# A change to a kernel

A Trainium2 kernel in raw Bass. Each change is traced through the code before it is run; then its result is given, and at the end why.

## The inputs

From the reference program:

~~~python
D_MODEL = 1024
BATCH = 1
SEQ = 512
DEPTH = 1
DEC_BATCH = 8
DEC_SEQ = 4
PAST_LEN = 4096
PAGE_SIZE = 128
HEAD_DIM = 64
NSA_HEADS = 8
NSA_KV_GROUPS = 2
NSA_REP = NSA_HEADS // NSA_KV_GROUPS
NSA_N_BRANCH = 3
CMP_BLOCK = 32
CMP_STRIDE = 16
CMP_SPAN = CMP_BLOCK // CMP_STRIDE
CMP_HIDDEN = 128
SEL_BLOCK = 64
N_SEL = 16
NSA_WINDOW = 512
BLOCKS_PER_PAGE = PAGE_SIZE // SEL_BLOCK
DIL_CONFIGS = ((128, 1), (512, 4), (2048, 16))
N_DIL_GROUPS = 3
DIL_HEADS = 8
SGU_CHUNK = 128
SGU_GROUPS = 8
SGU_WIDTH = SGU_GROUPS * HEAD_DIM
D_FF = 4 * D_MODEL
N_BRANCHES = 3
NSA_Q_W = NSA_HEADS * HEAD_DIM
NSA_KV_W = NSA_KV_GROUPS * HEAD_DIM
DIL_W = DIL_HEADS * HEAD_DIM
COL_SPLITS = (NSA_Q_W, 2 * NSA_N_BRANCH * NSA_KV_W, NSA_N_BRANCH * NSA_HEADS, 3 * N_DIL_GROUPS * DIL_W, 2 * SGU_WIDTH, N_BRANCHES * D_MODEL)
D_IN = sum(COL_SPLITS)
SPLIT_POINTS = tuple(int(c) for c in np.cumsum(COL_SPLITS)[:-1])
BLOCK_Q = 128
SEL_Q_BLOCK = 32
FORCED_SCORE = 1e4
RMS_EPS = 1e-6
~~~

The reference program's inputs, by name, type and shape:

~~~text
x_prompt: float32 [1, 512, 1024]
x_sample: float32 [8, 4, 1024]
cache_cmp_kv: float32 [320, 1, 128, 2, 2, 64]
cache_sel_kv: float32 [320, 1, 128, 2, 2, 64]
cache_win_kv: float32 [8, 1, 512, 2, 2, 64]
cache_dil1_kv: float32 [8, 1, 128, 2, 8, 64]
cache_dil2_kv: float32 [8, 1, 512, 2, 8, 64]
cache_dil3_kv: float32 [8, 1, 2048, 2, 8, 64]
page_table: int32 [8, 32]
norm_mix_g: float32 [1, 1024]
w_in: float32 [1, 1024, 10008]
cmp_pe: float32 [1, 2, 32, 64]
cmp_w1: float32 [1, 2, 2048, 128]
cmp_b1: float32 [1, 2, 128]
cmp_w2: float32 [1, 2, 128, 64]
sgu_ln_g: float32 [1, 512]
sgu_ln_b: float32 [1, 512]
sgu_w: float32 [1, 8, 128, 128]
sgu_b: float32 [1, 8, 128]
w_branch_a: float32 [1, 512, 1024]
w_branch_b: float32 [1, 512, 1024]
w_branch_c: float32 [1, 512, 1024]
w_out: float32 [1, 1024, 1024]
norm_mlp_g: float32 [1, 1024]
w_up: float32 [1, 1024, 4096]
w_down: float32 [1, 4096, 1024]
norm_final_g: float32 [1024]
~~~

## The kernel

This version passes the check below. Parts that the changes do not touch are left out, as marked.

~~~python
from contextlib import ExitStack
import numpy as np
import concourse.bass as bass
from concourse import mybir
F32 = mybir.dt.float32
I32 = mybir.dt.int32
ALU = mybir.AluOpType
ACT = mybir.ActivationFunctionType
AX = mybir.AxisListType
P = 128
D = 1024
KD = D // P
SEQ = 512
B = 8
S = 4
NS = B * S
# ... lines 17 to 29 left out
JJ = 8
HID = 128
# ... lines 32 to 42 left out
UNIT = KD * P
# ... lines 44 to 49 left out
C_MC = C_HEAD
C_M4 = C_MC + 512
C_M16 = C_M4 + 512
# ... lines 53 to 56 left out
C_END = C_TRI + P
# ... lines 58 to 67 left out
def shape_constants():
# ... lines 69 to 73 left out
    for at, d in ((C_MC, 1), (C_M4, 4), (C_M16, 16)):
# ... lines 75 to 123 left out
def weight_stream(w_in, w_a, w_b, w_c, w_out, w_up, w_down):
    w = np.zeros((N_UNITS, P, UNIT), np.float32)
# ... lines 126 to 139 left out
    for i in range(4):
        w[U_V + i] = v[:, 2 * i:2 * i + 2].reshape(P, UNIT)
# ... lines 142 to 147 left out
    for f in range(12):
# ... lines 149 to 152 left out
        w[U_BR + f] = np.concatenate([cols(br[f % 3], c) for c in two], 1).reshape(P, UNIT)
    for j in range(8):
        w[U_OUT + j] = cols(w_out, P * j + np.arange(P))[:, [0, 2, 4, 6, 1, 3, 5, 7]].reshape(P, UNIT)
    for j in range(32):
        unit(U_UP + j, w_up, P * j + np.arange(P))
    for j in range(8):
        m = cols(w_down, P * j + np.arange(P))
        for q in range(4):
            k = 8 * q + np.array([0, 2, 4, 6, 1, 3, 5, 7])
            w[U_DN + 8 * (j // 2) + 2 * q + j % 2] = m[:, k].reshape(P, UNIT)
    return w
def sample_caches(cmp, sel, win, dil):
    n = len(cmp)
    out = {
        "cmp_pages": cmp.reshape(n, 4, 2, JJ, 2, 2, G, DH).transpose(0, 5, 4, 7, 2, 6, 3, 1
# ... lines 168 to 183 left out
class Chain:
    def __init__(self, eng, sem):
        self.eng, self.sem, self.n, self.base, self.per = eng, sem, 0, 0, 0
    def on(self, eng):
        self.eng = eng
# ... lines 189 to 196 left out
    def wait(self):
        at = self.base + self.n
        hold(self.eng, self.sem, at)
# ... lines 200 to 207 left out
def hold(eng, sem, value):
    if not isinstance(value, int):
        eng.wait_ge(*MET)
    eng.wait_ge(sem, value)
def trunk(nc, t):
    ctx = ExitStack()
    with ctx:
        def sb(name, shape, stack=ctx, dt=F32):
            return stack.enter_context(nc.sbuf_tensor(name, shape, dt))
        def sem(name):
            return ctx.enter_context(nc.semaphore(name))
        banks = [ctx.enter_context(nc.psum_tensor(f"bank{i}", [P, 512], F32)) for i in range(8)]
        con = sb("con", [P, C_END])
# ... lines 221 to 228 left out
        qkS = sb("qkS", [P, 4, 9, NS])
        bgate = sb("bgate", [P, 2, 3])
        ident = con[:, C_ID:C_ID + P]
        ones = con[:, C_ONE:C_ONE + P]
# ... lines 233 to 246 left out
        def bulk_copies(eng, n):
            for name, b in bulk[sent["n"]:sent["n"] + n]:
# ... lines 249 to 251 left out
                if sent["n"] and sent["n"] % 2 == 0:
                    eng.wait_ge(sm["bulk_done"], 16 * sent["n"])
                m = {"dil3": 73, "dil2": 16, "dil1": 4, "win": 4}[name]
                eng.dma_start(
# ... lines 256 to 266 left out
        def unit_landed(eng, u, turn=0, per=0):
            hold(eng, w_landed[u % RING], turn * (per // RING * 16) + 16 * (u // RING + 1))
# ... lines 269 to 274 left out
        w1 = sb("w1", [P, 2, 16, HID], pc)
# ... lines 276 to 287 left out
        wr = sb("wring", [P, RING, UNIT], pR)
# ... lines 289 to 321 left out
        s_gexp = sem("gate_tanh")
        s_gate = sem("gate_ready")
        s_uo = sem("u_ready")
        s_vz = sem("v_bank_ready")
        s_vz_read = sem("v_rows_scaled")
        s_gel0 = sem("v_rows_squared")
        s_xg = sem("input_weighted")
        s_rr = sem("deviations_turned")
        s_gel1 = sem("gelu_square")
        s_gel2 = sem("gelu_inner")
        s_gel3 = sem("gelu_tanh")
        s_ln = sem("ln_centred")
        s_lnv = sem("ln_squares_summed")
        s_std = sem("ln_deviation")
        s_v_ready = sem("v_ready")
        s_ws = sem("spatial_weights_ready")
        s_mix = sem("mixed_ready")
        s_rows = sem("gate_rows_landed")
        s_scr = sem("scratch_written")
        s_sgl = sem("sgu_landed")
        s_cw = sem("cmp_weights_landed")
        s_stat = sem("rows_written")
        def squares_pe(pe, k):
            pe.wait_ge(sm["sq_ready"], k + 1)
            for hf in range(2):
                last = pe.matmul(banks[hf][:, 0:HT], ones, sq(k)[:, HT * hf:HT * hf + HT],
                                 start=(k == 0), stop=(k == KD - 1))
            if k == KD - 1:
                last.then_inc(sm["ss_ready"], 1)
        ROWS = (NI,) + tuple(range(NI))
        def rows_of(i):
            return P if i < NI else NS
        def v_bank(i):
            return banks[4 + i] if i < NI else banks[3]
        def v_product(pe, i, k):
            m = rows_of(i)
            return pe.matmul(v_bank(i)[0:m, :], xT[:, k, i * P:i * P + m],
                             ring_slot(wr, U_V + k // 2)[:, (k % 2) * 512:(k % 2) * 512 + 512],
                             start=(k == 0), stop=(k == KD - 1))
        def t_tile(pe, wr, u, n, turn=0, per=0, m=P):
            unit_landed(pe, u, turn, per)
            w = ring_slot(wr, u)
            for k in range(KD):
                pe.matmul(banks[n % 2][0:m, 0:HT], w[:, k * P:k * P + m], hT[:, k, 0:HT],
                          start=(k == 0), stop=(k == KD - 1))
            for k in range(KD):
                last = pe.matmul(banks[2 + n % 2][0:m, 0:HT], w[:, k * P:k * P + m],
                                 hT[:, k, HT:NT], start=(k == 0), stop=(k == KD - 1))
            return last
        def mix_bank(n):
            return banks[(1, 4, 5, 0)[n]]
        CHUNKS = 4 * B
        CHUNKS_FIRST = 4
        NBLOCKS = 32
        cx_even = (wr[:, 2:4, :].rearrange("p u n -> p (u n)"), row[:, 0:2 * UNIT])
# ... lines 377 to 382 stand in the diff
            eng.wait_ge(s_xl[c % 2 if c // 2 % 2 == 0 else 2], 256 * (c // 4 + 1))
        def page_of(page, v):
            return t["cmp_pages"][bass.ds(page, 1), v, :, :].rearrange("o p n -> (o p) n")
        def load_even(sp, q, v):
            for i in range(16):
                if i % 8 == 0:
                    pages = page_numbers(mybir.EngineType.SP, q // 2 * PAGES + 16 * (q % 2) + i, 8)
                sp.dma_start(cx_even[v][:, P * i:P * i + P], page_of(pages[i % 8], v)
                             ).then_inc(s_xl[v], 16)
        def load_odd(sp, q):
            for i in range(16):
                if i % 8 == 0:
                    pages = page_numbers(mybir.EngineType.SP, q // 2 * PAGES + 16 * (q % 2) + i, 8)
                sp.dma_start(cx_odd[:, :, P * i:P * i + P],
                             t["cmp_pages"][bass.ds(pages[i % 8], 1), :, :, :].rearrange(
                                 "o v p n -> p (o v) n")).then_inc(s_xl[2], 16)
        with nc.Block() as block:
            @block.sync
            def _(sp):
                sp.dma_start(con[:, 0:C_HEAD], t["con"][:, 0:C_HEAD]).then_inc(sm["const_landed"], 16)
                sp.dma_start(norm_g[:, :, :], t["norm_g"]).then_inc(sm["const_landed"], 16)
                for k in range(KD):
                    sp.dma_start(xT[:, k, :], t["xT"][:, k, :]).then_inc(x_landed[k], 16)
                    if k in (0, 3):
                        load_units(sp, wr, k // 3, 1)
                load_units(sp, wr, 2, RING - 2)
                sp.dma_start(con[:, C_HEAD:C_M4], t["con"][:, C_HEAD:C_M4]).then_inc(s_sgl, 16)
                sp.dma_start(con[:, C_M1:], t["con"][:, C_M1:]).then_inc(s_sgl, 16)
                sp.dma_start(row[:, R_SGU:], t["row"][:, R_SGU:]).then_inc(s_sgl, 16)
                sp.dma_start(ln_gb[:, 0, :], t["ln_g"].to_broadcast([P, 512])
                             ).then_inc(s_sgl, 16)
                sp.dma_start(ln_gb[:, 1, :], t["ln_b"].to_broadcast([P, 512])
                             ).then_inc(s_sgl, 16)
                sp.dma_start(wsT[:, :, :], t["wsT"]).then_inc(s_sgl, 16)
                sp.dma_start(ws4[:, :, :], t["ws4"]).then_inc(s_sgl, 16)
                for hh in range(2):
                    sp.dma_start(bs[hh * DH:hh * DH + DH, :, :],
                                 t["bs"][hh:hh + 1].to_broadcast([DH, 4, P + NS])).then_inc(s_sgl, 16)
                sp.dma_start(pt[:, :], t["page_table"]).then_inc(s_sgl, 16)
                load_units(sp, wr, RING, U_DIL - RING)
                sp.dma_start(w1[:, :, :, :], t["w1"]).then_inc(s_cw, 16)
                sp.dma_start(w2[:, :, :], t["w2"]).then_inc(s_cw, 16)
                sp.dma_start(pe_t[:, :, :], t["pe_t"]).then_inc(s_cw, 16)
                sp.dma_start(b1[:, :], t["b1"]).then_inc(s_cw, 16)
                sp.wait_ge(s_ws, 1)
                sp.wait_ge(sm["w_used"], 16)
                load_even(sp, 0, 0)
                sp.wait_ge(s_t_read, 14)
                sp.wait_ge(s_t_readS, 10)
                sp.dma_start(t["kvT"], kvT[:, :, :]).then_inc(sm["out_done"], 16)
                sp.dma_start(t["kvS"], kvS[:, :, :]).then_inc(sm["out_done"], 16)
                load_even(sp, 0, 1)
                sp.wait_ge(s_v_ready, NI + 1)
                sp.dma_start(t["sgu_v"], vn[0:NS, NI, :]).then_inc(sm["out_done"], 16)
                sp.wait_ge(s_tr_read, 4)
                for g in range(G):
                    sp.dma_start(t["scr_gate"][:, g].rearrange("b s r c -> b s (r c)"),
                                 gate_s[:, 12 * g:12 * g + 12]).then_inc(s_scr, 16)
                sp.dma_start(t["scr_v"], newn[:, 0:2, :]).then_inc(s_scr, 16)
            @block.gpsimd
# ... lines 443 to 448 stand in the diff
                for k in range(KD):
                    act.wait_ge(x_landed[k], 16)
                    act.activation(sq(k), xT[:, k, :], ACT.Square).then_inc(sm["sq_ready"], 1)
                act.wait_ge(sm["const_landed"], 32)
                act.wait_ge(sm["ss_ready"], 1)
                for hf in range(2):
                    last = act.activation(rstd[:, HT * hf:HT * hf + HT], banks[hf][:, 0:HT], ACT.Sqrt,
                                          scale=1.0 / D, bias=con[:, C_EPS:C_EPS + 1])
                last.then_inc(sm["std_ready"], 1)
                def a_half(n):
                    act.wait_ge(sm["w_used"], n + 5)
                    dst = qaT[:, n, :] if n < 4 else kvT[:, n - 8, :]
                    act.activation(dst[:, 0:HT], banks[n % 2][:, 0:HT], ACT.Copy).then_inc(s_t_read, 1)
                for i, at in enumerate(ROWS):
                    m = rows_of(at)
                    act.wait_ge(s_vz_read, i + 1)
                    if i:
                        act.wait_ge(s_lnv, i)
                    act.activation(tmp[0:m, 0:512], vn[0:m, at, :], ACT.Square).then_inc(s_gel0, 1)
                    act.wait_ge(s_gel2, i + 1)
                    act.activation(tmp2[0:m, 0:512], tmp2[0:m, 0:512], ACT.Tanh,
                                   scale=GELU_C).then_inc(s_gel3, 1)
                    act.wait_ge(s_ln, i + 1)
                    act.activation(tmp[0:m, 0:512], vn[0:m, at, :], ACT.Square,
                                   accum_out=var[0:m, at:at + 1]).then_inc(s_lnv, 1)
                    if i >= 2:
                        a_half(i - 2)
                a_half(3)
                for n in range(4):
                    act.wait_ge(sm["w_used"], 9 + n)
                    if n:
                        act.wait_ge(s_uo, n)
                    else:
                        act.wait_ge(s_lnv, NI + 1)
                    bP, bS = banks[n % 2], banks[2 + n % 2]
                    act.activation(uT[:, n, 0:HT], bP[:, 0:HT], ACT.Copy)
                    act.activation(uT[:, n, HT:NT], bS[:, 0:HT], ACT.Copy)
                    act.activation(tmp[:, 0:HT], bP[:, 0:HT], ACT.Square)
                    act.activation(tmp[:, HT:NT], bS[:, 0:HT], ACT.Square).then_inc(s_t_read, 1)
                    act.wait_ge(s_gel2, 6 + n)
                    act.activation(tmp2[:, :], tmp2[:, :], ACT.Tanh, scale=GELU_C).then_inc(s_gel3, 1)
                act.activation(var[:, :], var[:, :], ACT.Sqrt, scale=1.0 / 512,
                               bias=con[:, C_EPS + 1:C_EPS + 2]).then_inc(s_std, 1)
                for n in range(8, 14):
                    a_half(n)
                act.wait_ge(sm["w_used"], 19)
                act.activation(gate_t[:, 0:HT], banks[0][0:24, 0:HT], ACT.Tanh, scale=0.5)
                act.activation(gate_t[:, HT:NT], banks[2][0:24, 0:HT], ACT.Tanh,
                               scale=0.5).then_inc(s_t_read, 1)
            @block.vector
            def _(dve):
                ch = dve_chain.on(dve)
                dve.wait_ge(sm["const_landed"], 32)
                ch.count(dve.memset(var[:, :], 1.0))
                for k in range(KD):
# ... lines 504 to 532 left out
                for i, at in enumerate(ROWS):
# ... lines 534 to 550 left out
                    dve.tensor_scalar(v, v, mean[0:m, 0:1], None, ALU.subtract).then_inc(s_ln, 1)
# ... lines 552 to 572 left out
                for h in range(8):
                    dve.tensor_tensor(wsT[:, h, :], wsT[:, h, :], con[:, C_TRI:C_TRI + P], ALU.mult)
# ... lines 575 to 658 left out
                        last = pe.transpose(banks[6 + j][:, i * P:i * P + P],
                                            kvT[:, kv, i * P:i * P + P], ident)
                last.then_inc(s_tr_ready, 1)
                pe.wait_ge(s_ws, 1)
                pe.wait_ge(s_v_ready, NI + 1)
                for n in range(4):
                    if n == 3:
                        pe.wait_ge(s_t_read, 15)
                        pe.wait_ge(s_tr_read, 2)
                        for j, kv in enumerate((3, 5, 4, 5)):
                            pe.transpose(banks[6][0:NS, j * P:j * P + P], kvS[:, kv, :], ident)
                        pe.wait_ge(s_gate, 1)
                        for i in range(NI + 1):
                            m = rows_of(i)
                            last = pe.transpose(banks[7][0:m, i * 24:i * 24 + 24],
                                                gate_t[:, i * P:i * P + m], ident[0:24, 0:24])
                        last.then_inc(s_tr_ready, 1)
                    for c in range(NI + 1):
                        m = rows_of(c)
                        for hh in range(2):
                            h = 2 * n + hh
                            r = slice(hh * DH, hh * DH + DH)
                            dst = mix_bank(n)[r, c * P:c * P + P] if c < NI \
                                else banks[3][r, n * NS:n * NS + NS]
                            w = wsT[:, h, :] if c < NI else ws4[:, h, :]
                            last = pe.matmul(dst, vn[0:m, c, h * DH:h * DH + DH], w, start=True,
                                             stop=True)
                    last.then_inc(s_mix, 1)
        p1.close()
        s_bias = sem("cmp_bias_ready")
        s_cx = sem("cmp_rows_ready")
        s_hid = sem("cmp_hidden_summed")
        s_c1 = sem("cmp_first_half")
        s_c2 = sem("cmp_joined")
        s_c3 = sem("cmp_square")
        s_c4 = sem("cmp_inner")
        s_c5 = sem("cmp_tanh")
        s_c6 = sem("cmp_gelu")
        s_ck = sem("cmp_kv_summed")
        s_ckr = sem("cmp_kv_ready")
        s_sc = sem("scores_ready")
        s_sread = sem("scores_read")
        s_mx = sem("maxima_ready")
        s_exp = sem("exp_ready")
        s_prob = sem("probs_ready")
        s_tp = sem("group_ready")
        s_ptc = sem("group_copied")
        p2 = ExitStack()
        SEGP = SEQ // 16
        cxp = sb("cxp", [P, 2, JJ, 2 * SEGP + 2], p2)
        hidp = sb("hidp", [HID, 2, G, SEGP], p2)
        sqp = sb("sqp", [HID, 2, G, SEGP], p2)
        kcP = sb("kcP", [P, NC_P], p2)
        vcP = sb("vcP", [NC_P, P], p2)
        hid = sb("hid", [HID, 2, 2, G, NSEG + 2], p2)
# ... lines 714 to 721 stand in the diff
        s_hs = sem("cmp_hidden_squared")
        s_hi = sem("cmp_hidden_inner")
        s_ht = sem("cmp_hidden_tanh")
        s_ho = sem("cmp_hidden_ready")
        def hidden_pe(pe, kv):
            if kv:
                pe.wait_ge(s_c2, 1)
            for hf in range(2):
                for jj in range(JJ):
                    last = pe.matmul(banks[4 + hf][:, 0:2 * SEGP + 2], w1[:, kv, 8 * hf + jj, :],
                                     cxp[:, kv, jj, :], start=(jj == 0), stop=(jj == JJ - 1))
            last.then_inc(s_hid, 1)
        def second_pe(pe):
            pe.wait_ge(s_c6, 2)
            for g in range(G):
                pe.matmul(banks[4][g * DH:g * DH + DH, 0:NC_P], w2[:, 0, :], hidp[:, 0, g, 0:NC_P],
                          start=True, stop=True)
            for g in range(G):
                last = pe.matmul(banks[5][0:NC_P, g * DH:g * DH + DH], hidp[:, 1, g, 0:NC_P],
                                 w2[:, 1, :], start=True, stop=True)
            last.then_inc(s_ck, 1)
        def bias_dve(dve, ch, kv):
            dve.wait_ge(s_hid, kv + 1)
            x = bias[:, kv:kv + 1]
            ch.link(dve.tensor_tensor(x, banks[4][:, 2 * SEGP:2 * SEGP + 1], b1[:, kv:kv + 1],
                                      ALU.add))
            dve.tensor_tensor(x, x, banks[5][:, 2 * SEGP + 1:2 * SEGP + 2],
                              ALU.add).then_inc(s_bias, 1)
        def hidden_act(act, kv):
            act.wait_ge(s_bias, kv + 1)
            act.activation(hidp[:, kv, :, :],
                           banks[4][:, 0:2 * SEGP].rearrange("p (g s) -> p g s", g=G),
                           ACT.Identity, bias=bias[:, kv:kv + 1]).then_inc(s_c1, 1)
            act.wait_ge(s_c2, kv + 1)
            act.activation(sqp[:, kv, :, 0:NC_P], hidp[:, kv, :, 0:NC_P], ACT.Square).then_inc(s_c3, 1)
        def tanh_act(act, kv):
            act.wait_ge(s_c4, kv + 1)
            x = sqp[:, kv, :, 0:NC_P]
            act.activation(x, x, ACT.Tanh, scale=GELU_C * GELU_A).then_inc(s_c5, 1)
        def join_dve(dve, kv):
            dve.wait_ge(s_c1, kv + 1)
            h = hidp[:, kv, :, 0:NC_P]
            dve.tensor_tensor(h, h, banks[5][:, 0:2 * SEGP].rearrange(
                "p (g s) -> p g s", g=G)[:, :, 1:SEGP], ALU.add).then_inc(s_c2, 1)
        def inner_dve(dve, kv):
            h, q = hidp[:, kv, :, 0:NC_P], sqp[:, kv, :, 0:NC_P]
            dve.wait_ge(s_c3, kv + 1)
            dve.scalar_tensor_tensor(out=q, in0=q, scalar=1.0 / GELU_A, in1=h, op0=ALU.add,
                                     op1=ALU.mult).then_inc(s_c4, 1)
        def outer_dve(dve, kv):
            h, q = hidp[:, kv, :, 0:NC_P], sqp[:, kv, :, 0:NC_P]
            dve.wait_ge(s_c5, kv + 1)
            dve.scalar_tensor_tensor(out=h, in0=q, scalar=1.0, in1=h, op0=ALU.add,
                                     op1=ALU.mult).then_inc(s_c6, 1)
        PAIRS = [(r, i) for i in range(NI - 1, -1, -1) for r in range(R)]
        def pair(n):
            r, i = PAIRS[n]
            return r, i, P * (i + 1)
        FIRST_GROUP2 = [0]
        for n in range(len(PAIRS)):
            FIRST_GROUP2 += [FIRST_GROUP2[-1] + PAIRS[n][1] + 3 + (n % 2 == 1)]
        GROUPS2 = FIRST_GROUP2[-1]
        def projects(n, last):
            return n % 2 == 1 and (n == len(PAIRS) - 1) == last
        def group2_at(n, kind, k=0):
            if kind == "project":
                return FIRST_GROUP2[n + 1] - 1 if projects(n, True) else FIRST_GROUP2[n]
            return FIRST_GROUP2[n] + projects(n, False) + {"flip": k, "sum": PAIRS[n][1] + 2}[kind]
        def group2_free_pe(pe, n):
            if n >= 2:
                pe.wait_ge(s_ptc, n - 1)
        def tiles2(n):
            return att[:, 2560 * (n % 2):2560 * (n % 2) + 2560].rearrange("p (h c) -> p h c", h=2)
        flat_b = obT[:, :, :].rearrange("p t q -> p (t q)")
        flipped = [flat_b[:, 0:1024], flat_b[:, 1024:2048]]
        flipped_c = [att[:, 5120:5248], att[:, 5248:5376]]
        class Parts:
            def __init__(self):
                self.n, self.left = 0, 3 * CHUNKS_FIRST
            def step(self):
                self.left = min(6, 3 * CHUNKS - self.n)
            def take(self, n=None):
                n = self.left if n is None else min(n, self.left)
# ... lines 805 to 823 stand in the diff
                kv = c % 2
                if part == 0:
                    chunk_landed(pe, c)
# ... lines 827 to 834 stand in the diff
                for jj in range(JJ):
                    w, rows = ((w1[:, kv, jj, :], x[:, :, 1, :, jj, :]),
                               (w1[:, kv, JJ + jj, :], x[:, :, 0, :, jj, :]),
                               (w_diff[kv][:, P * jj:P * jj + P], d[:, :, :, jj, :]))[part]
                    last = pe.matmul(
                        banks[6 + c % 2][:, P * part:P * part + P].rearrange(
                            "p (g a m) -> p g a m", g=G, m=4),
                        w, rows.rearrange("p a g m -> p g a m"), start=(jj == 0), stop=(jj == JJ - 1))
                if part == 2:
                    last.then_inc(s_x, 1)
        def chunk_blocks(c, shift):
            b, h, kv = c // 4, c // 2 % 2, c % 2
            at = 1 + P * h - shift
            return hid[:, b % 2, kv, :, at:at + P].rearrange("p g (m e) -> p g m e", e=2)
        def chunk_product(c, part):
            return banks[6 + c % 2][:, P * part:P * part + P].rearrange("p (g m) -> p g m", g=G)
        def both(x):
            return x.unsqueeze(3).to_broadcast([P, G, 64, 2])
        def parts_act(act, parts):
            for n in parts:
                c = n // 3
                if n % 3 < 2:
                    continue
                b = c // 4
                act.wait_ge(s_x, c + 1)
                if c % 4 == 0 and b >= 2:
                    act.wait_ge(s_tp, group2_at(2 * b - 3, "project") + 1)
                act.activation(chunk_blocks(c, 0), both(chunk_product(c, 0)), ACT.Identity,
                               bias=bias[:, c % 2:c % 2 + 1]).then_inc(s_xe, 1)
        def parts_dve(dve, ch, parts):
            for n in parts:
                c = n // 3
                if n % 3 < 2:
                    continue
                dve.wait_ge(s_xe, c + 1)
                even = chunk_blocks(c, 0)[:, :, :, 0]
# ... lines 871 to 876 stand in the diff
            if b or kv:
                act.wait_ge(s_ho, 2 * b + kv)
            act.activation(hsq[:, :, 0:NC_S], hid[:, b % 2, kv, :, 1:1 + NC_S],
                           ACT.Square).then_inc(s_hs, 1)
        def inner_unit_dve(dve, n, kv):
            b = n // 2
            q = hsq[:, :, 0:NC_S]
            dve.wait_ge(s_hs, 2 * b + kv + 1)
            dve.scalar_tensor_tensor(out=q, in0=q, scalar=1.0 / GELU_A,
                                     in1=hid[:, b % 2, kv, :, 1:1 + NC_S],
                                     op0=ALU.add, op1=ALU.mult).then_inc(s_hi, 1)
        def tanh_unit_act(act, n, kv):
            b = n // 2
            act.wait_ge(s_hi, 2 * b + kv + 1)
            act.activation(hsq[:, :, 0:NC_S], hsq[:, :, 0:NC_S], ACT.Tanh,
                           scale=GELU_C * GELU_A).then_inc(s_ht, 1)
        def outer_unit_dve(dve, n, kv):
            b = n // 2
            h = hid[:, b % 2, kv, :, 1:1 + NC_S]
            dve.wait_ge(s_ht, 2 * b + kv + 1)
            dve.scalar_tensor_tensor(out=h, in0=hsq[:, :, 0:NC_S], scalar=1.0, in1=h, op0=ALU.add,
                                     op1=ALU.mult).then_inc(s_ho, 1)
        def project_pe(pe, n):
            b, at = n // 2, group2_at(n, "project")
            bank = banks[4 + at % 2]
            pe.wait_ge(s_ho, 2 * b + 2)
            group2_free_pe(pe, at)
            h = hid[:, b % 2]
            for g in range(G):
                pe.matmul(bank[g * DH:g * DH + DH, 0:NC_S], w2[:, 0, :], h[:, 0, g, 1:1 + NC_S],
                          start=True, stop=True)
            for c, m in enumerate((P, NC_S - P)):
                for g in range(G):
                    to = 256 + c * P + g * DH
                    last = pe.matmul(bank[0:m, to:to + DH], h[:, 1, g, 1 + c * P:1 + c * P + m],
                                     w2[:, 1, :], start=True, stop=True)
            last.then_inc(s_tp, 1)
        def project_act(act, n):
            b, at = n // 2, group2_at(n, "project")
            bank = banks[4 + at % 2]
            act.wait_ge(s_tp, at + 1)
            act.activation(kc[:, b, 0:NC_S], bank[:, 0:NC_S], ACT.Copy, scale=0.5)
            act.activation(vc[:, b, 0, :], bank[:, 256:256 + P], ACT.Copy, scale=0.5)
            act.activation(vc[0:P - 1, b, 1, :], bank[0:P - 1, 256 + P:512], ACT.Copy,
                           scale=0.5).then_inc(s_ptc, 1)
        def scores2_ab_pe(pe, n):
            r, i, w = pair(n)
            if n:
                pe.wait_ge(s_sread, 2 * n)
            for m, kv in ((0, 2), (2, 4)):
                for hh in range(2):
                    p = slice(hh * DH, hh * DH + DH)
                    last = pe.matmul(banks[m + hh][:, 0:w], qaT[p, r, i * P:i * P + P], kvT[p, kv, 0:w],
                                     start=True, stop=True)
            last.then_inc(s_sc, 1)
# ... lines 932 to 999 left out
        def mask2_ab_dve(dve, ch, n):
            r, i, w = pair(n)
            T = tiles2(n)
            causal = con[:, C_MC + 384 - P * i:C_MC + 512]
# ... lines 1004 to 1010 left out
        def max2_dve(dve, ch, n):
# ... lines 1012 to 1018 left out
            mask = con[:, C_CMP + 32 * i:C_CMP + 32 * i + NC_P]
# ... lines 1020 to 1026 left out
            ch.wait()
            ch.link(dve.tensor_reduce(m[:, :, 0], T[:, :, 2 * w:2 * w + NC_P], AX.X, ALU.max))
            dve.tensor_scalar(att_m[:, n % 2, :], att_m[:, n % 2, :], -SCALE, None,
                              ALU.mult).then_inc(s_mx, 2)
        def exp2_act(act, n):
            r, i, w = pair(n)
            T = tiles2(n)
            act.wait_ge(s_mx, 2 * n + 2)
            for hh in range(2):
                for k, (at, c) in enumerate(((2 * w, NC_P), (0, w), (w, w))):
                    x = T[:, hh, at:at + c]
                    last = act.activation(x, x, ACT.Exp, scale=SCALE,
                                          bias=att_m[:, n % 2, 3 * hh + k:3 * hh + k + 1],
                                          accum_out=att_d[:, n % 2, 3 * hh + k:3 * hh + k + 1])
                last.then_inc(s_exp, 1)
        def norm2_dve(dve, ch, n):
            r, i, w = pair(n)
            T, d = tiles2(n), att_d[:, n % 2, :]
            d3 = d.rearrange("p (h k) -> p h k", h=2)
            dve.wait_ge(s_exp, 2 * n + 2)
            valid = con[:, C_CMV + 32 * i:C_CMV + 32 * i + NC_P]
            ch.count(dve.tensor_tensor(T[:, 0, 2 * w:2 * w + NC_P], T[:, 0, 2 * w:2 * w + NC_P], valid,
                                       ALU.mult))
            ch.link(dve.tensor_tensor(T[:, 1, 2 * w:2 * w + NC_P], T[:, 1, 2 * w:2 * w + NC_P], valid,
                                      ALU.mult))
            ch.link(dve.tensor_reduce(d3[:, :, 0], T[:, :, 2 * w:2 * w + NC_P], AX.X, ALU.add))
            ch.link(dve.tensor_scalar(d3[:, :, 0], d3[:, :, 0], 1e-30, None, ALU.max))
            ch.link(dve.reciprocal(d, d))
            gates = gate_n[:, i, :].rearrange("p (h r k) -> p h r k", h=2, r=R)[:, :, r, :]
            ch.link(dve.tensor_tensor(d3, d3, gates, ALU.mult))
            for hh in range(2):
                if hh:
                    for g in range(2):
                        x = T[:, g, 2 * w:2 * w + NC_P]
                        ch.count(dve.tensor_scalar(x, x, d[:, 3 * g:3 * g + 1], None, ALU.mult))
                for k in range(2):
                    x = T[:, hh, w * k:w * k + w]
                    ins = dve.tensor_scalar(x, x, d[:, 3 * hh + 1 + k:3 * hh + 2 + k], None, ALU.mult)
                    if k == 0:
                        ch.count(ins)
                    else:
                        ins.then_inc(s_prob, 1)
        with nc.Block() as block:
            @block.sync
            def _(sp):
                for q in range(1, CHUNKS // 2):
                    if q % 2:
                        if q >= 3:
                            sp.wait_ge(s_x, 2 * q - 2)
                        load_odd(sp, q)
                    else:
                        for v in range(2):
                            sp.wait_ge(s_x, 2 * q - 3 + v)
                            load_even(sp, q, v)
                sp.wait_ge(s_x, CHUNKS)
# ... lines 1082 to 1093 stand in the diff
                for i in range(2):
# ... lines 1095 to 1102 stand in the diff
            def _(act):
                fill = Parts()
                for kv in range(2):
                    hidden_act(act, kv)
                for kv in range(2):
                    tanh_act(act, kv)
                parts_act(act, fill.take(6))
                act.wait_ge(s_ck, 1)
                act.activation(kcP[:, :], banks[4][:, 0:NC_P], ACT.Copy, scale=0.5)
                act.activation(vcP[:, :], banks[5][0:NC_P, 0:P], ACT.Copy, scale=0.5).then_inc(s_ckr, 1)
                parts_act(act, fill.take(3))
                exp2_act(act, 0)
                parts_act(act, fill.take())
                for n in range(len(PAIRS)):
                    r, i, w = pair(n)
                    fill.step()
                    if n % 2 == 0:
                        square_act(act, n, 0)
                    parts_act(act, fill.take(1 if i == 3 else 2))
                    if projects(n, False):
                        project_act(act, n)
                    for k in range(i + 1):
                        flip2_act(act, n, k)
                        parts_act(act, fill.take(1))
                    flip2_c_act(act, n)
                    parts_act(act, fill.take(1))
                    if n % 2 == 0:
                        tanh_unit_act(act, n, 0)
                    if n + 1 < len(PAIRS):
                        exp2_act(act, n + 1)
                    if n % 2 == 0:
                        square_act(act, n, 1)
                    values2_act(act, n)
                    if n % 2 == 0:
                        tanh_unit_act(act, n, 1)
                    parts_act(act, fill.take())
                    if projects(n, True):
                        project_act(act, n)
            @block.vector
            def _(dve):
                ch = dve_chain.on(dve)
                fill = Parts()
                dve.wait_ge(s_cw, 64)
                ch.count(dve.memset(hid[:, :, :, :, 0:1], 0))
                for kv in range(2):
                    for g in range(G):
                        for j2 in range(2):
                            src = kvT[g * DH:g * DH + DH, kv, :].rearrange(
                                "p (a s j t) -> p t a j s", a=SEQ // P, s=8, t=2)[:, j2]
                            dst = cxp[j2 * DH:j2 * DH + DH, kv, :, SEGP * g:SEGP * g + SEGP]
                            ch.count(dve.tensor_copy(dst.rearrange("p j (a s) -> p a j s", s=8), src))
                    dve.tensor_copy(cxp[:, kv, :, 2 * SEGP:2 * SEGP + 2],
                                    pe_t[:, kv, :].rearrange("p (f j) -> p j f", f=2)).then_inc(s_cx, 1)
                mask2_ab_dve(dve, ch, 0)
                for kv in range(2):
# ... lines 1158 to 1168 left out
                for n in range(len(PAIRS)):
# ... lines 1170 to 1187 left out
                    elif n < 8:
                        out, x, y = (("T1", "T3", "B11"), ("T2", "B22", "T1"), ("T3", "B22", "T3"),
                                     ("T4", "B21", "T2"))[n // 2]
                        ch.link(dve.tensor_tensor(HH[out], HH[x], HH[y], ALU.subtract))
                    parts_dve(dve, ch, fill.take())
            @block.tensor
            def _(pe):
                fill = Parts()
                scores2_ab_pe(pe, 0)
                pe.wait_ge(s_cw, 64)
# ... lines 1198 to 1232 left out
        w1f = w1[:, :, :, :].rearrange("p k j h -> p (k j h)")
# ... lines 1234 to 1237 left out
        u2, u3 = con[:, C_MC:C_MC + HT], con[:, C_CMP:C_CMP + HT]
# ... lines 1239 to 1322 left out
        def weights_dve(dve, p, n):
# ... lines 1324 to 1326 left out
            if n == 0:
# ... lines 1328 to 1330 left out
                dve.tensor_tensor(a21, a11, a21, ALU.subtract).then_inc(s_pw, 1)
            elif n == 1:
                dve.wait_ge(s_pw, 4 * p + 1)
                dve.tensor_tensor(sum2, sum1, a11, ALU.subtract).then_inc(s_pw, 1)
            else:
                dve.wait_ge(s_pw, 4 * p + 3)
                dve.tensor_tensor(a12, a12, sum2, ALU.subtract).then_inc(s_pw, 1)
# ... lines 1338 to 1387 left out
        def projected(eng, t, units):
            eng.wait_ge(s_ps, 7 * (5 * t + (3 if units == 6 else 5)))
# ... lines 1390 to 1475 left out
        def mask3_dve(dve, ch, b, groups):
            t, i, w, wc, first, nt = step_of(b)
            for g in groups:
                at, bank, n = ((2 * w, 0, wc), (0, 0, w), (w, 2, w))[g]
                m = (con[:, C_M1 + (P if i == 0 else 0):C_M1 + 256],
                     con[:, C_M4 + 384 - P * i:C_M4 + 512], con[:, C_M16 + 384 - P * i:C_M16 + 512])[g]
# ... lines 1482 to 1509 left out
        with nc.Block() as block:
            @block.sync
            def _(sp):
# ... lines 1513 to 1529 left out
                sp.dma_start(con[:, C_M4:C_M1], t["con"][:, C_M4:C_M1]).then_inc(s_m4, 16)
# ... lines 1531 to 1577 left out
            def _(dve):
# ... lines 1579 to 1594 left out
                for b in range(STEPS):
# ... lines 1596 to 1601 left out
                    if b % 4 == 0:
                        p = b // 4
                        projected(dve, p, 9)
                        ch.count(dve.tensor_copy(qkS[:, p, :, :], dq2[:, p % 2, :, SEQ:NT]))
# ... lines 1606 to 1621 left out
                ch.count(dve.tensor_tensor(HH["T3"], HH["B22"], HH["T3"], ALU.subtract))
# ... lines 1623 to 1694 left out
        dvn = con[0:3 * S, C_HEAD:C_HEAD + GB * 512].rearrange("p (j n) -> p j n", j=GB)
        gw = [xk[:, UNIT * i:UNIT * i + UNIT] for i in range(2)]
# ... lines 1697 to 1734 left out
        def quad_landed(eng, n):
            for who in range(2):
                got = sum(quad_shares(m)[who] for m in range(n % NQ, n + 1, NQ))
                if quad_shares(n)[who]:
                    eng.wait_ge(s_ql[n % NQ][who], 16 * got)
        def quad_read(eng, n):
            name, gg, c = QUADS[n]
            if name == "win_k":
                eng.wait_ge(s_w, gg + 1)
            elif name == "sel":
                eng.wait_ge(s_s, 8 * gg + c + 1)
            elif name == "sel_v":
                eng.wait_ge(s_e, 10 * gg + c + 1)
            elif name == "win_v":
                eng.wait_ge(s_e, 10 * gg + 9)
            elif name == "dil_k":
                eng.wait_ge(s_ds, 9 * gg + c + 1)
            else:
                eng.wait_ge(s_dvv, 10 * gg + c + 1)
        def load_quad(eng, engine, who, n):
# ... lines 1755 to 1757 left out
            if n >= NQ:
                quad_read(eng, n - NQ)
            slot = ring[:, n % NQ, :, :]
            done = s_ql[n % NQ][who]
            if name in ("sel", "sel_v"):
                kv = int(name == "sel_v")
                for j in (2 * who, 2 * who + 1):
                    pages = page_numbers(engine, (GB * gg + j) * PAGES + 4 * c, 4)
                    for i, page in enumerate(pages):
                        eng.dma_start(
# ... lines 1768 to 1782 left out
            eng.dma_start(slot, src).then_inc(done, 16)
# ... lines 1784 to 1815 left out
        def select_dve(dve, ch, gg):
# ... lines 1817 to 1836 left out
            ch.link(dve.tensor_scalar(sc[:, :], sc[:, :], TAKEN, 1.0, ALU.is_equal, ALU.subtract))
            ch.link(dve.tensor_scalar(sc[:, :], sc[:, :], -NEG, None, ALU.mult))
        def window_pe(pe, gg):
# ... lines 1840 to 1850 left out
            for g in range(3):
                for k in range(4):
                    for j in range(GB):
                        new = slice(S * (GB * gg + j), S * (GB * gg + j) + S)
                        pe.matmul(banks[3][NS * j:NS * j + NS, S * g:S * g + S],
                                  lq[gg][:, j, g, 32 * k:32 * k + 32], qkS[:, k, 3 + g, new],
# ... lines 1857 to 2111 left out
        with nc.Block() as block:
# ... lines 2113 to 2171 left out
            def _(dve):
# ... lines 2173 to 2181 left out
                for gg in range(2):
                    ch.link(dve.memset(lq[gg][:, :, :, :], 0.0))
                    for g in range(3):
                        for hh in range(2):
                            rows = slice(hh * DH, hh * DH + DH)
                            last = dve.tensor_copy(
                                lq[gg][rows, :, g, :].rearrange(
                                    "p j (k c) -> p j k c", c=34)[:, :, :, hh:hh + 25:8],
                                qkS[rows, :, g, 16 * gg:16 * gg + 16].rearrange(
# ... lines 2191 to 2252 left out
        wr7 = sb("wring7", [P, 6, UNIT], p6)
# ... lines 2254 to 2276 left out
        def stream_landed(eng, x):
            s = x % 6
            eng.wait_ge(w_landed[s], 16 * (-(-(U_MIX + GP - s) // RING) + x // 6 + 1))
# ... lines 2280 to 2301 left out
        def input_sum(dve, b, n):
            out, x, y = {"T1": ("T1", "T3", "B11"), "T2": ("T2", "B22", "T1"),
                         "T3": ("T3", "B22", "T3"), "T4": ("T4", "B21", "T2")}[n]
            return dve.tensor_tensor(b[out], b[x], b[y], ALU.subtract)
        def weight_sum(dve, w, n):
            out, x, y, op = (("S1", "S3", "A22", ALU.add), ("S2", "S1", "A11", ALU.subtract),
                             ("S3", "A11", "S3", ALU.subtract), ("S4", "A12", "S2", ALU.subtract))[n]
# ... lines 2309 to 2314 left out
        def made6(eng, at, n):
            if n == 3:
                eng.wait_ge(s_bu, at + 1)
            else:
                eng.wait_ge(s_bm, 6 * at + ORDER.index(n) + 1)
# ... lines 2320 to 2537 left out
        homes += [con[:, C_MC:C_MC + QT], con[:, C_MC + QT:C_MC + 2 * QT],
                  row[:, 0:QT], row[:, QT:2 * QT],
                  qkS[:, :, :, :].rearrange("p a b q -> p (a b q)")[:, 0:QT]]
# ... lines 2541 to 2556 left out
        def pair_landed(eng, v):
            for x in range(U7 + 2 * v, U7 + 2 * v + 2):
                stream_landed(eng, x)
# ... lines 2560 to 2574 left out
        with nc.Block() as block:
# ... lines 2576 to 2589 left out
            def _(act):
                def root(n, hf, bank):
                    act.wait_ge(sm["ss_ready"], 2 * n + hf)
                    act.activation(rstd[:, HT * hf:HT * hf + HT], bank[:, 0:HT], ACT.Sqrt,
                                   scale=1.0 / D, bias=con[:, C_EPS:C_EPS + 1]
# ... lines 2595 to 2805 left out
_IN = [("xT", (P, KD, NT)), ("con", (P, C_END)), ("row", (P, R_END)), ("norm_g", (P, 3, KD)),
       ("w", (N_UNITS, P, UNIT)), ("ln_g", (1, 512)), ("ln_b", (1, 512)), ("wsT", (P, 8, P)),
       ("ws4", (NS, 8, NS)), ("bs", (2, 4, P + NS)),
       ("w1", (P, 2, 16, HID)), ("w2", (HID, 2, DH)), ("pe_t", (P, 2, 16)), ("b1", (HID, 2)),
# ... lines 2810 to 2815 left out
def kernel(x_prompt, x_sample, cache_cmp_kv, cache_sel_kv, cache_win_kv, cache_dil1_kv,
# ... lines 2817 to 2823 left out
    con, row = shape_constants()
    a = {
        "xT": x.reshape(NT, KD, P).transpose(2, 1, 0),
        "con": con, "row": row,
# ... lines 2828 to 2836 left out
        "w1": f(cmp_w1)[0].reshape(2, 16, P, HID).transpose(2, 0, 1, 3),
# ... lines 2838 to 2866 left out
    kv = o["kvT"].transpose(2, 1, 0).reshape(1, 1, SEQ, 3, 2, G, DH)
# ... lines 2868 to 2879 left out
~~~

## The check

Each version is built for the chip and then run in the instruction-level simulator with its race detector on. The run must end, and the outputs must be finite and agree with the reference within bounds. A version can fail by a data race, a semaphore race, a deadlock, NaN or inf, wrong values, a read of memory that it has not written, or a refusal by the build. The simulator fills memory that was never written with NaN and refuses most reads of bytes that still belong to an earlier tile.

## Change 1, to the kernel above

~~~diff
--- before.py
+++ after.py
@@ -377,6 +377,8 @@
         cx_odd = wr[:, :, :].rearrange("p (h u) n -> p h (u n)", h=3)[:, 0::2, :]
         s_xl = [sem("even_keys_landed"), sem("even_values_landed"), sem("odd_pages_landed")]
         s_x = sem("chunk_summed")
+        w_diff = (qkS[:, :, :, :].rearrange("p a b q -> p (a b q)")[:, 0:UNIT], con[:, C_M4:C_M4 + UNIT])
+        s_wd = sem("weights_subtracted")
         def chunk_home(c):
             return cx_even[c % 2] if c // 2 % 2 == 0 else cx_odd[:, c % 2, :]
         def chunk_landed(eng, c):
@@ -443,6 +445,11 @@
             def _(pool):
                 pool.wait_ge(s_sgl, 16 * 10)
                 bulk_copies(pool, 4)
+                pool.wait_ge(s_cw, 64)
+                for kv in range(2):
+                    pool.tensor_tensor(w_diff[kv].rearrange("p (j h) -> p j h", j=JJ),
+                                       w1[:, kv, 0:JJ, :], w1[:, kv, JJ:2 * JJ, :],
+                                       ALU.subtract).then_inc(s_wd, 1)
             @block.scalar
             def _(act):
                 ch = Chain(act, sm["act_chain"])
@@ -714,8 +721,6 @@
         hsq = att[:, 5376:5376 + G * NSEG].rearrange("p (g s) -> p g s", g=G)
         cx_diff = (sb("cx_diff", [P, UNIT], p2)[:, :],
                    cxp[:, :, :, :].rearrange("p v j n -> p (v j n)")[:, 0:UNIT])
-        w_diff = (qkS[:, :, :, :].rearrange("p a b q -> p (a b q)")[:, 0:UNIT], con[:, C_M4:C_M4 + UNIT])
-        s_wd = sem("weights_subtracted")
         s_xd = sem("segments_subtracted")
         s_xe = sem("chunk_first_half_read")
         s_xa = sem("chunk_joined")
@@ -805,19 +810,15 @@
                 self.left -= n
                 self.n += n
                 return range(self.n - n, self.n)
-        def diff_pool(pool, c):
-            chunk_landed(pool, c)
+        def diff(eng, c):
+            chunk_landed(eng, c)
             if c >= 2:
-                pool.wait_ge(s_x, c - 1)
+                eng.wait_ge(s_x, c - 1)
             elif c == 1:
-                pool.wait_ge(s_hid, 2)
+                eng.wait_ge(s_hid, 2)
             x = chunk_home(c).rearrange("p (a e n) -> p a e n", a=16, e=2)
-            pool.tensor_tensor(cx_diff[c % 2].rearrange("p (a n) -> p a n", a=16),
-                               x[:, :, 0, :], x[:, :, 1, :], ALU.subtract).then_inc(s_xd, 1)
-        def weights_pool(pool, kv):
-            pool.tensor_tensor(w_diff[kv].rearrange("p (j h) -> p j h", j=JJ),
-                               w1[:, kv, 0:JJ, :], w1[:, kv, JJ:2 * JJ, :],
-                               ALU.subtract).then_inc(s_wd, 1)
+            eng.tensor_tensor(cx_diff[c % 2].rearrange("p (a n) -> p a n", a=16),
+                              x[:, :, 0, :], x[:, :, 1, :], ALU.subtract).then_inc(s_xd, 1)
         def parts_pe(pe, parts):
             for n in parts:
                 c, part = n // 3, n % 3
@@ -827,8 +828,8 @@
                     if c >= 2:
                         pe.wait_ge(s_xa, c - 1)
                 if part == 2:
-                    if c < 2:
-                        pe.wait_ge(s_wd, kv + 1)
+                    if c == 0:
+                        pe.wait_ge(s_wd, 2)
                     pe.wait_ge(s_xd, c + 1)
                 x = chunk_home(c).rearrange("p (a e g j m) -> p a e g j m", a=16, e=2, g=G, j=JJ)
                 d = cx_diff[c % 2].rearrange("p (a g j m) -> p a g j m", a=16, g=G, j=JJ)
@@ -871,6 +872,8 @@
                 ch.link(dve.tensor_tensor(even, even, chunk_product(c, 2), ALU.add))
                 x = chunk_blocks(c, 1)
                 dve.tensor_tensor(x, x, both(chunk_product(c, 1)), ALU.add).then_inc(s_xa, 1)
+                if c + 2 < CHUNKS:
+                    diff(dve, c + 2)
         def square_act(act, n, kv):
             b = n // 2
             act.wait_ge(s_xa, 4 * b + 4)
@@ -1082,12 +1085,8 @@
                 load_units(sp, wr, U_DIL, RING)
             @block.gpsimd
             def _(pool):
-                pool.wait_ge(s_cw, 64)
-                for kv in range(2):
-                    weights_pool(pool, kv)
-                    diff_pool(pool, kv)
-                for c in range(2, 4):
-                    diff_pool(pool, c)
+                for c in range(2):
+                    diff(pool, c)
                 pool.wait_ge(s_scr, 48)
                 pool.dma_start(bgate[:, :, :], t["scr_gate"].rearrange(
                     "(t j) g s r c -> (j g s r) t c", t=2)).then_inc(s_rows, 16)
@@ -1095,8 +1094,6 @@
                     for b in range(B):
                         pool.dma_start(t["new_win"][b, 512 - S:512, P * i:P * i + P],
                                        newn[S * b:S * b + S, 2 + i, :]).then_inc(sm["store_done"], 16)
-                for c in range(4, CHUNKS):
-                    diff_pool(pool, c)
                 pool.wait_ge(s_rows, 16)
                 pool.wait_ge(sm["store_done"], 16 * 2 * B)
             @block.scalar
~~~

### Trace

1. The hunks, in order.
 - Hunk 1: `w_diff` and `s_wd` are declared before the first block. `w_diff[0]` is the first 1024 columns of `qkS`, and `w_diff[1]` is `con[:, C_M4:C_M4 + 1024]`.
 - Hunk 2: the pool computes both weight differences in block 1, after `s_cw` 64.
 - Hunk 3: the old declarations go.
 - Hunk 4: `diff_pool` becomes `diff(eng, c)` with the same waits; `weights_pool` goes.
 - Hunk 5: PE waits `s_wd` 2 at c == 0 only, where it waited kv + 1 for c 0 and 1.
 - Hunk 6: after chunk c, the DVE runs `diff(dve, c + 2)`.
 - Hunks 7 and 8: the pool keeps only chunks 0 and 1 in block 2. The weights, chunks 2 and 3, and the loop `range(4, CHUNKS)` go.

2. Names and sizes in hunk 1. `qkS` is [P, 4, 9, 32], which is 1152 columns, so 1024 fit. `con` and `qkS` are allocated before the new lines. C_M4 to C_M16 is 512 columns, and 512 more end the range at C_M4 + 1024. No space is added, and the semaphore count stays the same.

3. Are the bytes of `w_diff[1]` overwritten or needed in block 1? SP loads `con[:, 0:C_HEAD]`, `con[:, C_HEAD:C_M4]` and `con[:, C_M1:]`. The M4 and M16 columns are skipped and arrive only in the third block through `con[:, C_M4:C_M1]`. C_M1 is defined in an omitted line, but the printed loads leave exactly C_M4 to C_M1 open. `con[:, C_TRI...]`, read by the DVE in block 1, lies elsewhere by name. Printed block 1 lines do not touch `qkS`; its first printed write outside `w_diff` is `qkS[:, p, :, :]` in the third block. Block 1 has omitted lines that cannot be checked.

4. Is `w1` present when the pool reads it in block 1? Four DMAs increment `s_cw` by 16 each: `w1`, `w2`, `pe_t`, `b1`. The wait for 64 is therefore the full total, and no partial count can meet it. The Trainium skill's DMA page requires the full increment before data counts as landed; 64 is that for all four. SP issues them without waiting on the pool's new work, so the pool is not stuck. Both operands and the output are SBUF, legal for GpSimd.

5. Hunk 5: `s_wd` has two increments, both from the pool. PE waits for 2 before the first part 2, so c = 1 is covered by PE program order. This count is unambiguous.

6. The diff buffers by hand. `cx_diff[0]` is its own tensor; `cx_diff[1]` is `cxp`, 2·8·66 = 1056 columns. Pool c = 0 waits only for landing. Pool c = 1 waits `s_hid` 2, after `hidden_pe` has read `cxp`. DVE c = 2 writes `cx_diff[0]` with `s_x` ≥ 1, so chunk 0's part 2 has read it. DVE c = 3 writes `cx_diff[1]` with `s_x` ≥ 2. The last is c + 2 = 31 at c = 29, with `s_x` ≥ 30. If the counts mean what they say, slot reuse is ordered.

7. Can the DVE hang in `diff`? At c = 4 it asks for chunk 6, q = 3, whose load waits `s_x` 4, while `s_xe` ≥ 5 already implies `s_x` ≥ 5. At c = 2 it asks for chunk 4, q = 2, v = 0: the load waits `s_x` 1. At c = 6 it asks for chunk 8, whose load waits `s_x` 2·4 − 3 = 5. At c = 29, chunk 31, q = 15: the load waits `s_x` 28. Each is met by work that precedes the DVE's own wait, so no cycle appears.

8. The count of `s_xd`. Before the change every increment came from the pool, chunks 0 to 31 in order, so `pe.wait_ge(s_xd, c + 1)` named exactly one instruction. Now chunks 0 and 1 come from the pool and 2 to 31 from the DVE. Is pool chunk 1 ordered before DVE chunk 2?
 - DVE chunk 2 follows `dve.wait_ge(s_xe, 1)`. That increment follows the ACT's `s_x` 1, which follows PE chunk 0, part 2, with waits `s_wd` 2 and `s_xd` 1. Only pool chunk 0 is in this chain.
 - `diff(dve, 2)` adds `chunk_landed(dve, 2)`, that is `s_xl[2]` ≥ 256, and `s_x` ≥ 1. Neither involves pool chunk 1.
 - Pool chunk 1 waits `s_xl[1]` ≥ 256 and `s_hid` 2, then runs 1024 elements on GpSimd. Nothing on the DVE waits for it.

9. Does the loading order close the gap? SP issues `load_even(sp, 0, 1)` in block 1 and `load_odd(sp, 1)` in block 2, on different semaphores. Even with both landed, the pool's own instruction has no order against the DVE.

10. Could another wait on the DVE close it before chunk 0? Parts of the DVE and PE programs are omitted. However, the only printed consumer of pool chunk 1's completion is PE's `s_xd` 2 at chunk 1, part 2, and `parts_pe` runs the parts in order. The DVE reaches `diff(dve, 2)` inside chunk 0's iteration of `parts_dve`, before `dve.wait_ge(s_xe, 2)`, the first printed wait tied to chunk 1. No printed line closes it.

11. The consequence: with pool chunk 0 done, `s_xd` is 1. The second increment may be the pool's chunk 1 or the DVE's chunk 2. PE's `wait_ge(s_xd, 2)` can pass on the DVE's, and PE then reads `cx_diff[1]` while the pool may still be writing it. The wait for 3 at c = 2 needs both, so later counts settle; from there only DVE increments follow, in order.

12. Remaining places. `diff` has two SBUF inputs starting at the same partition, so the quadrant hang does not apply. `ch.link` chains are unaffected, since `diff` does not use `ch`. The DVE's earlier `even` and `x` writes touch `hid`, not `cx_diff`. The pool's bgate DMA and `new_win` stores keep their waits `s_scr` 48 and `s_rows`.

13. Weighing: the weight move and the slot reuse hold on the printed lines. The fault is two engines incrementing `s_xd` with no order between increments 2 and 3, while PE waits for 2. The unordered write and read of `cx_diff[1]` follows from that wait being ambiguous, so the semaphore race ranks before the data race. Since the missing order is structural, a race detector should report it even if timing happens to favour the pool. The forecast is a semaphore race on `s_xd`.

Verdict before the run: it fails with a semaphore race (chance of passing: 12 in 100).

### Result

The version failed with a semaphore race.

~~~text
SemaphoreRace: DVE (I-4506) increments semaphore 175:segments_subtracted from 2 to 3 and is not ordered after PE (I-5446)'s wait for it >= 2, which can be met by Pool (I-3962) (incremented it to 2) and also by this update: on hardware the wait may pass after either.
~~~

## Trying a fix

Step 8 found this, and step 11 its consequence: Pool (I-3962) is chunk 1's increment to 2, DVE (I-4506) chunk 2's to 3, PE (I-5446) the wait for 2. The DVE must wait for both pool increments before `diff(dve, 2)`; its later increments follow in program order.

~~~diff
--- before.py
+++ after.py
@@ -873,4 +873,6 @@
                 x = chunk_blocks(c, 1)
                 dve.tensor_tensor(x, x, both(chunk_product(c, 1)), ALU.add).then_inc(s_xa, 1)
+                if c == 0:
+                    dve.wait_ge(s_xd, 2)
                 if c + 2 < CHUNKS:
                     diff(dve, c + 2)
~~~

Before the DVE's first increment only the pool's two exist, so the new wait is exact, and every DVE increment comes after those that PE's wait for 2 counts. A deadlock is unlikely: `s_xe` 1 follows `hidden_act(act, 1)`, hence `s_hid` 2, and chunk 1's pages are issued in block 1. The remaining risk is a fault in left-out block 1 lines touching `qkS` or `w_diff[1]`, hidden so far. Chance of passing: 88 in 100.

The patched version passed the check.

The pass confirms that the new order removes the race and that the run ends; the patched version was not run on a chip. The patch cures the fault, since the DVE's increments now follow both of the pool's. It gives up the overlap of the DVE's chunk 2 difference with the pool's chunk 1. The "must" of the try is too strict: an order of the DVE's first increment after PE's wait for 2 would also be safe. The wait could as well stand in `diff` at c == 2. The risk in left-out lines did not show.

## Why change 1 failed

For a wait for at least a count, an increment that the wait did not count is safe if it is ordered after the wait, or after the increments that the wait counted. The DVE's chunk 2 increment was ordered neither after PE's wait for 2 nor after the pool's chunk 1 increment.

By the code a chip can be harmed: if the DVE's increment arrives second, PE can read `cx_diff[1]` before the pool has finished writing it. That order was not run. Before change 1, the pool made every increment, chunk by chunk.

The trace in hindsight. Step 8 decided it, by walking the chain behind `dve.wait_ge(s_xe, 1)` and finding only pool chunk 0 in it. Step 11 is false in "The wait for 3 at c = 2 needs both, so later counts settle". If the DVE's chunk 2 meets PE's wait for 2, then `s_x` 2 and `s_xe` 2 follow, and the DVE's chunk 3 can bring the count to 3 with pool chunk 1 still missing; the later counts up to 31 can be met one increment short of the pool in the same way. The clause after it, that from there only DVE increments follow, falls with it. The finding depends on neither. The other recounted numbers hold: 1056 columns of `cxp`, load waits 4, 1, 5 and 28, and `s_x` 30 for chunk 31. The patched version's pass supports the early weight move and the DVE's loading order in the simulator. Step 3 rested on left-out lines of block 1, and took the place of `C_TRI` from its name; step 10 also left parts of the DVE and PE programs unseen.

To carry over. When part of a loop's increments of one semaphore moves to another engine, list for each waited value the increments that the wait counts, and check that every other increment that could meet it is ordered after that wait or after the increments that it counts. Reaching the new engine through an earlier chunk's chain does not order it after the old engine's later chunk.
